# A change to a kernel

A Trainium2 kernel in Tile. Each change is traced through the code before it is run; then its result is given, and at the end why.

## The inputs

From the reference program:

~~~python
D_MODEL = 2048
BATCH = 1
SEQ = 256
DEPTH = 1
N_HEADS = 16
QK_NOPE_DIM = 128
ROPE_DIM = 64
V_HEAD_DIM = 128
Q_LORA_RANK = 512
KV_LORA_RANK = 512
MLA_WIDTH = N_HEADS * V_HEAD_DIM
CONV_WIDTH = D_MODEL
CONV_K = 3
ROPE_THETA = 10000.0
RMS_EPS = 1e-6
BLOCK_Q = 128
IN_SPLIT = [
    Q_LORA_RANK,
    KV_LORA_RANK,
    ROPE_DIM,
    MLA_WIDTH,
    CONV_WIDTH,
    CONV_WIDTH,
    CONV_WIDTH,
    CONV_WIDTH,
    D_MODEL,
    D_MODEL,
]
IN_TOTAL = sum(IN_SPLIT)
kernel_name = "hybrid_mla_shortconv_gated_merge"
_drawn_inputs = setup_inputs
def setup_inputs(seed: int = 0) -> dict:
    key = jax.random.key(seed)
    ks = jax.random.split(key, 16)
    f32 = jnp.float32
    def w(k, shape, fan_in):
        return jax.random.normal(k, shape, f32) * (fan_in ** -0.5)
    def gain(k, n):
        return 1.0 + 0.02 * jax.random.normal(k, (n,), f32)
    x = jax.random.normal(ks[0], (BATCH, SEQ, D_MODEL), f32)
    start = jax.random.randint(ks[1], (BATCH, 1), 0, 1024, dtype=jnp.int32)
    positions = start + jnp.arange(SEQ, dtype=jnp.int32)[None, :]
    return {
        "x": x,
        "positions": positions,
        "pre_norm_g": gain(ks[2], D_MODEL),
        "w_in": w(ks[3], (D_MODEL, IN_TOTAL), D_MODEL),
        "q_a_norm_g": gain(ks[4], Q_LORA_RANK),
        "w_q_b": w(ks[5], (Q_LORA_RANK, N_HEADS * (QK_NOPE_DIM + ROPE_DIM)), Q_LORA_RANK),
        "kv_a_norm_g": gain(ks[6], KV_LORA_RANK),
        "w_kv_b": w(ks[7], (KV_LORA_RANK, N_HEADS * (QK_NOPE_DIM + V_HEAD_DIM)), KV_LORA_RANK),
        "conv_w": w(ks[8], (CONV_K, CONV_WIDTH), CONV_K),
        "w_o_mla": w(ks[9], (MLA_WIDTH, D_MODEL), MLA_WIDTH),
        "w_o_conv": w(ks[10], (CONV_WIDTH, D_MODEL), CONV_WIDTH),
        "w_out": w(ks[11], (D_MODEL, D_MODEL), D_MODEL),
        "post_norm_g": gain(ks[12], D_MODEL),
    }
def setup_inputs(seed=0):
    import zlib
    import numpy as np
    out = dict(_drawn_inputs(seed))
    spreads = {}
    factors = {'q_a_norm_g': 8.0, 'kv_a_norm_g': 8.0, 'post_norm_g': 4.103}
    for name, (base, spread) in spreads.items():
        noise = np.random.default_rng([zlib.crc32(name.encode()), seed]).standard_normal(out[name].shape)
        drawn = base * np.exp(spread * noise) if base else spread * noise
        out[name] = __import__('jax').numpy.asarray(drawn.astype(out[name].dtype))
    for name, factor in factors.items():
        out[name] = (out[name] * factor).astype(out[name].dtype)
    return out
~~~

## The kernel

This version passes the check below. Parts that the changes do not touch are left out, as marked.

~~~python
import math
from contextlib import ExitStack
import numpy as np
import concourse.bass as bass
import concourse.tile as tile
from concourse import mybir
from concourse._compat import with_exitstack
from concourse.masks import make_causal_mask, make_identity
F32 = mybir.dt.float32
F32R = mybir.dt.float32r
I32 = mybir.dt.int32
AF = mybir.ActivationFunctionType
ALU = mybir.AluOpType
PSUM = bass.MemoryType.PSUM
P = 128
S = 256
NT = S // P
D = 2048
KD = D // P
H = 16
DN = 128
DR = 64
DV = 128
R = 512
KR = R // P
HG = 2
NG = H // HG
HV = 4
NV = H // HV
EPS = 1e-6
SCALE = 1.0 / math.sqrt(DN + DR)
MASKED = -3e38
UNIT = 2048
LINE = 32
HALF = UNIT // 2
SQ = S // 4
XW = S + R
PV = {}
_at = 0
for _name, _n in (
    ("pre_g", KD), ("q_g", KR), ("kv_g", KR),
    ("freq", 1), ("sign", 1),
):
    PV[_name] = (_at, _n)
    _at += _n
PV_N = _at
def _two_pi():
    from fractions import Fraction
    return Fraction("6.28318530717958647692528676655900576839433879875021164195")
def _parts_exact(bits, n):
    from fractions import Fraction
    x = _two_pi()
    out = []
    for _ in range(n):
        e = math.frexp(float(x))[1]
        q = Fraction(2) ** (e - bits)
        c = (x / q).__floor__() * q
        out.append(float(c))
        x -= c
    return out
FINE = _parts_exact(9, 7)
COARSE = _parts_exact(16, 3)
_terms = [(2.0**29 * c, 0, c) for c in FINE] + [(2.0**14 * c, 1, c) for c in FINE]
TERMS = [(w, c) for m, w, c in sorted(_terms, reverse=True) if m > 2.0**-29]
@with_exitstack
def tile_layer(ctx: ExitStack, tc: tile.TileContext, xw, x, pos, pvec, post_g, wc, wz, wcv, wkr, wqk, wqr, wv, cwr, wsq, out):
    nc = tc.nc
    def matmul(*a, **kw):
        return tc.keep_in_program_order(nc.tensor.matmul(*a, **kw))
    def transpose(*a):
        return tc.keep_in_program_order(nc.tensor.transpose(*a))
    const = ctx.enter_context(tc.tile_pool(name="const", bufs=1))
    top = ctx.enter_context(tc.tile_pool(name="top", bufs=1, side="right"))
    ssq = top.tile([P, NT, LINE // 2], F32, name="ssq")
    part = top.tile([P, LINE], F32, name="part")[:, :NT]
    row_s = [top.tile([P, LINE], F32, name=f"fss{t}")[:, :1] for t in range(NT)]
    row_r = [top.tile([P, LINE], F32, name=f"frr{t}")[:, :1] for t in range(NT)]
    top.tile([P, 184], F32, name="top_pad")
    wpool = ctx.enter_context(tc.tile_pool(name="wpool", bufs=1))
    psum = ctx.enter_context(tc.tile_pool(name="psum", bufs=1, space=PSUM))
    dram = ctx.enter_context(tc.tile_pool(name="dram", bufs=1, space=bass.MemoryType.DRAM))
    plan = []
    def add(ap, width=UNIT):
        plan.append((ap, width))
        return len(plan) - 1
    u_qa = [add(xw[i], 2 * XW) for i in range(KD // 2)]
    u_ckv = [add(wc[k]) for k in range(4)]
    u_kr = add(wkr, HALF)
    u_gate, u_head, u_grp = [[0] * 4 for _ in range(NV)], [[0] * 4 for _ in range(H)], {}
    made = {h: [] for h in range(H)}
    for h in range(H):
        g, second = divmod(h, HG)
        if g + 1 < NG:
            made[h].append(("a" if second else "r", g + 1))
    first = [("a", 0), ("r", 0), ("v", 0)]
    order = []
    for h in range(H):
        if h % HV == 0:
            order += [("z", 4 * (h // HV) + i) for i in range(2)]
            order += [("v", h // HV)] if h else []
            order += [("z", 4 * (h // HV) + i) for i in range(2, 4)]
        order += (first if h == 0 else []) + [(h, 0), (h, 1), (h, 2)] + made[h] + [(h, 3)]
    for i, j in order:
        if i == "z":
            u_gate[j // 4][j % 4] = add(wz[j // 4, j % 4])
        elif i in ("a", "r", "v"):
            u_grp[i, j] = add({"a": wqk, "r": wqr, "v": wv}[i][j], R if i == "r" else UNIT)
        else:
            u_head[i][j] = add(wcv[i, j])
    u_d = [[[add(wsq[n, c, k]) for k in range(4)] for n in range(4)] for c in range(4)]
    out_order = [(c, k) for c in range(2) for k in range(3)] + [(0, 3), (1, 3)]
    out_order += [(c, k) for c in (2, 3) for k in range(4)]
    u_out = {ck: add(wsq[4, ck[0], ck[1]]) for ck in out_order}
    raws, splits, early = {}, {}, {}
    done = {"raw": 0, "split": 0}
    def load_raw(i):
        ap, w = plan[i]
        t = early.get(i)
        if t is None:
            t = wpool.tile([P, UNIT], F32, name=f"raw{i}", tag="raw", bufs=3)
        cuts = {0: (S, XW, 2 * XW), 1: (0, XW, 2 * XW), 2: (0, XW, 2 * XW)}.get(i, (0, w))
        for a, b in zip(cuts[:-1], cuts[1:]):
            nc.sync.dma_start(out=t[:, a:b], in_=ap[:, a:b])
        raws[i] = t
        if i == u_ckv[1]:
            tc.keep_in_program_order(nc.sync.dma_start(out=x_tok, in_=x))
    def split_unit(i):
        t, w = raws.pop(i), plan[i][1]
        parts = []
        if i == u_kr:
            t = t[:, :w].rearrange("p (k c) -> p k c", k=KD)
            for h in range(2):
                both = wpool.tile([P, HALF], F32R, name=f"whi{i}_{h}", tag="whi", bufs=5)
                both = both[:, :].rearrange("p (k j c) -> p k j c", k=KD // 2, j=2)
                ks = slice(h * KD // 2, (h + 1) * KD // 2)
                split_act(both[:, :, 0], both[:, :, 1], t[:, ks])
                parts.append(both.rearrange("p k j c -> p k (j c)"))
            splits[i] = parts
            return
        if i <= u_qa[-1]:
            hi, lo = (wpool.tile([P, HALF], F32R, name=f"{o}{i}", tag=o, bufs=5) for o in ("whi", "wlo"))
            for j in range(2):
                k, o = 2 * i + j, j * XW
                src = x_first if k == 0 else t[:, o : o + S]
                split_scaled(x_both, src, k)
                split_act(hi[:, j * R : (j + 1) * R], lo[:, j * R : (j + 1) * R], t[:, o + S : o + XW], True)
            splits[i] = [(hi, lo)]
            return
        for h in range(0, w, HALF):
            n = min(HALF, w - h)
            if u_out[3, 0] <= i < u_out[3, 3]:
                hi, lo = (op.tile([P, HALF], F32R, name=f"w{o}{i}_{h}") for o in ("hi", "lo"))
            else:
                hi = wpool.tile([P, HALF], F32R, name=f"whi{i}_{h}", tag="whi", bufs=5)
                lo = wpool.tile([P, HALF], F32R, name=f"wlo{i}_{h}", tag="wlo", bufs=5)
            split_act(hi[:, :n], lo[:, :n], t[:, h : h + n])
            parts.append((hi, lo))
        splits[i] = parts
    def ahead(i, raw=3, split=1):
        while done["raw"] < min(i + raw, len(plan)):
            load_raw(done["raw"])
            done["raw"] += 1
        while done["split"] < min(i + 1 + split, len(plan)):
            while done["raw"] <= done["split"]:
                load_raw(done["raw"])
                done["raw"] += 1
            split_unit(done["split"])
            done["split"] += 1
    def take(i):
        ahead(i)
        parts = splits.pop(i)
        def piece(j, n):
            o = j * n
            h, o = o // HALF, o % HALF
            return parts[h][0][:, o : o + n], parts[h][1][:, o : o + n]
        return piece
    def bank(name, tag="mm", bufs=4):
        return psum.tile([P, 512], F32, name=name, tag=tag, bufs=bufs)
    def product(ps, a, b, first, last):
        (ah, al), (bh, bl) = a, b
        matmul(ps, ah, bh, start=first, stop=False)
        matmul(ps, ah, bl, start=False, stop=False)
        matmul(ps, al, bh, start=False, stop=last)
    def halves(blocks):
        for ps, w, both, first, _ in blocks:
            matmul(ps[:, :], w[0], both, start=first, stop=False)
        for ps, w, both, _, last in blocks:
            matmul(ps[:, :S], w[1], both[:, :S], start=False, stop=last)
    def split_act(hi, lo, src, keep=False):
        a = nc.scalar.activation(hi, src, AF.Copy)
        b = nc.vector.tensor_tensor(lo, src, hi.bitcast(F32), op=ALU.subtract)
        if keep:
            tc.keep_in_program_order(a)
            tc.keep_in_program_order(b)
    pv = const.tile([P, -(-PV_N // LINE) * LINE + S], F32, name="pv")
    nc.scalar.dma_start(out=pv[:, :], in_=pvec)
    x_first = pv[:, -(-PV_N // LINE) * LINE :]
    def col(name, k=0):
        o, _ = PV[name]
        return pv[:, o + k : o + k + 1]
    ident = const.tile([P, P], F32, name="ident")
    make_identity(nc, ident[:, :])
    ones = const.tile([P, P], F32, name="ones")
    nc.gpsimd.memset(ones[:, :], 1.0)
    mhalf = const.tile([P, 1], F32, name="mhalf")
    nc.gpsimd.memset(mhalf[:, :], -0.5)
    hpi = const.tile([P, 1], F32, name="hpi")
    nc.gpsimd.memset(hpi[:, :], math.pi / 2)
    warm = const.tile([P, 1], F32, name="warm")
    nc.scalar.activation(warm[:, :], mhalf[:, :], AF.Sigmoid)
    idle = bank("idle", tag="st", bufs=1)
    for _ in range(9):
        matmul(idle[:, :P], ones[:, :], ones[:, :], start=True, stop=True)
    const.tile([P, LINE - 8 + 112], F32, name="const_pad")
    cos_t = const.tile([P, S], F32, name="cos_t")
    sin_t = const.tile([P, S], F32, name="sin_t")
    r_x = const.tile([P, S], F32, name="r_x")
    r_both = const.tile([P, LINE], F32, name="r_both")
    r_col, r_sq = r_both[:, :NT], r_both[:, NT : 2 * NT]
    main = ctx.enter_context(ExitStack())
    hp = main.enter_context(tc.tile_pool(name="hp", bufs=1))
    x_both = hp.tile([P, KD, 2 * S], F32R, name="x_both")
    fstack = main.enter_context(ExitStack())
    fp = fstack.enter_context(tc.tile_pool(name="fp", bufs=1, side="right"))
    at_f = fp.tile([P, H, S], F32, name="at_f")
    cv_f = fp.tile([P, KD, S], F32, name="cv_f")
    bstack = main.enter_context(ExitStack())
    bp = bstack.enter_context(tc.tile_pool(name="bp", bufs=1, side="right"))
    qa = bp.tile([P, KR, 2 * S], F32R, name="qa")
    ckv = bp.tile([P, KR, 2 * S], F32R, name="ckv")
    kr = bp.tile([P, 2, S], F32R, name="kr")
    mask = bp.tile([P, 3 * P], F32, name="mask")
    nc.gpsimd.memset(mask[:, :], 0.0)
    for o in (0, 2 * P):
        make_causal_mask(nc, mask[:, o : o + P], mask_val=MASKED)
    lat_f = {n: at_f[:, 4 * i : 4 * i + 4, :].rearrange("p (t k) s -> p t (k s)", t=NT) for i, n in enumerate(("qa", "ckv"))}
    kr_f, kr_g = at_f[:, 8, :], at_f[:, 9, :]
    x_tok = cv_f[:, :, :].rearrange("p (t k) s -> p t (k s)", t=NT)
    n = 2 * XW // S
    for i, area in enumerate((cv_f[:, :n, :], cv_f[:, n : 2 * n, :], at_f[:, H - n :, :])):
        early[u_qa[3 + i]] = area.rearrange("p k s -> p (k s)")
    def temp(name, shape=(P, S), dt=F32, bufs=2, tag=None):
        tag, n = tag or name.rstrip("0123456789_"), shape[-1]
        if n % LINE == 0:
            return bp.tile(list(shape), dt, name=name, tag=tag, bufs=bufs)
        return bp.tile([P, -(-n // LINE) * LINE], dt, name=name, tag=tag, bufs=bufs)[:, :n]
    def turned(src, via, n):
        via = via[:, : P * n]
        v = via.rearrange("p (q k x) -> p q k x", q=4, k=n)
        nc.vector.transpose(v.rearrange("p q k x -> p k q x"), src)
        far = dram.tile([P, P * n], F32, name="far", tag=f"far{n}", bufs=4)
        def go():
            f = far[:, :].rearrange("(q y) (i m) -> i y q m", q=4, i=4)
            for i in range(4):
                m = via[32 * i : 32 * i + 32, :].rearrange("y (q m) -> y q m", q=4)
                tc.keep_in_program_order(nc.gpsimd.dma_start(out=f[i], in_=m))
        def come(dst):
            tc.keep_in_program_order(nc.gpsimd.dma_start(out=dst, in_=far[:, :]))
        return go, come
    def by_rows(t, n):
        return t.rearrange("p (i k x) -> p k i x", i=4, k=n)
    def quarters(t):
        return t.rearrange("p k (i x) -> p k i x", i=4)
    def split_scaled(dst, src, k):
        if k == 0:
            a = nc.vector.tensor_scalar(dst[:, k, :S], src, col("pre_g", k), None, op0=ALU.mult)
        else:
            a = nc.scalar.activation(dst[:, k, :S], src, AF.Copy, scale=col("pre_g", k))
        tc.keep_in_program_order(a)
        tc.keep_in_program_order(
            nc.vector.scalar_tensor_tensor(
                dst[:, k, S:], src, col("pre_g", k), dst[:, k, :S].bitcast(F32), op0=ALU.mult, op1=ALU.subtract
            )
        )
    def squares(name, chunks):
        ss = temp(f"ss_{name}", (P, NT), tag="rms_s")
        for t, (src, junk) in enumerate(chunks):
            a = nc.scalar.activation(junk, src, AF.Square, accum_out=ss[:, t : t + 1])
            if name == "x":
                tc.keep_in_program_order(a)
        return ss
    def inverse_root(r, v):
        tc.keep_in_program_order(
            nc.gpsimd.tensor_tensor(r, v, mhalf[:, :].to_broadcast([P, NT]), op=ALU.pow)
        )
# ... lines 286 to 297 left out
    def input_rows(dgs):
        rb = bank("rb", tag="st", bufs=1)
        for t in range(NT):
            matmul(rb[:, t * P : (t + 1) * P], ones[:, :], dgs[t][:, :], start=True, stop=True)
        nc.scalar.activation(r_x[:, :], rb[:, :S], AF.Copy)
    def whole(dst, ps):
        t = temp("half")
        nc.scalar.activation(t[:, :], ps[:, S:], AF.Copy)
        nc.vector.tensor_tensor(dst, ps[:, :S], t[:, :], op=ALU.add)
    def rows(dst):
        nc.vector.tensor_tensor(dst, dst, r_x[:, :], op=ALU.mult)
    def tables():
# ... lines 310 to 314 left out
        y, n1, n2, r = (temp(f"ta_{n}", (P, SQ), bufs=1) for n in "ymnr")
        def scale(*a, **kw):
            tc.keep_in_program_order(nc.gpsimd.tensor_scalar(*a, **kw))
        def minus(*a):
            tc.keep_in_program_order(nc.gpsimd.tensor_tensor(*a, op=ALU.subtract))
        tc.keep_in_program_order(nc.gpsimd.tensor_copy(y[:, :], pi[:, :]))
        scale(r[:, :], y[:, :], col("freq"), None, op0=ALU.mult)
        def less(r, n, c):
            scale(y[:, :], n[:, :], c, None, op0=ALU.mult)
            minus(r[:, :], r[:, :], y[:, :])
# ... lines 325 to 353 left out
    def rope(src, dst):
        a, b = temp("rp_a", bufs=1), temp("rp_b", bufs=1)
        nc.vector.tensor_tensor(a[:, :], src, cos_t[:, :], op=ALU.mult)
        for q in range(4):
            i, o = slice(32 * q, 32 * q + 32), slice(32 * (q ^ 1), 32 * (q ^ 1) + 32)
            nc.vector.tensor_tensor(b[o, :], src[i, :], sin_t[i, :], op=ALU.mult)
        nc.vector.tensor_tensor(dst, a[:, :], b[:, :], op=ALU.add)
    def latent_products(pss, k, w, wk):
        cols = [x_both[:, k, o : o + P] for o in (0, P, S, S + P)]
        wh, wl_ = w(wk, R)
        for i, ws, first, last in ((0, wh, True, False), (2, wh, False, False), (0, wl_, False, True)):
            for t in range(NT):
                matmul(
                    pss[t][:, :], cols[i + t], ws, start=first and k == 0, stop=last and k == KD - 1
                )
    def latent_norm(name, pss):
        f = lat_f[name]
        ss = squares(name, [(pss[t][:, :], f[:, t, :]) for t in range(NT)])
        v, r = temp(f"v_{name}", (P, NT), tag="rms_v"), temp(f"r_{name}", (P, NT), tag="rms_r")
        nc.vector.scalar_tensor_tensor(v[:, :], ss[:, :], 1.0 / R, r_sq[:, :], op0=ALU.mult, op1=ALU.mult)
        nc.vector.tensor_scalar(v[:, :], v[:, :], EPS, None, op0=ALU.add)
        inverse_root(r[:, :], v[:, :])
        nc.vector.tensor_tensor(r[:, :], r[:, :], r_col[:, :], op=ALU.mult)
        for t in range(NT):
            nc.scalar.activation(f[:, t, :], pss[t][:, :], AF.Copy, scale=r[:, t : t + 1])
    def latent_turn(name, both, g, tags):
        f = lat_f[name]
        for j2 in range(2):
# ... lines 382 to 413 left out
    ps = bank("kr")
# ... lines 415 to 422 left out
    def key_rope():
        rows(kr_f)
        rope(kr_f, kr_f)
        split_act(kr[:, 0, :], kr[:, 1, :], kr_f)
    def pair(name, shape, bufs=1):
        return [temp(f"{name}_{n}", shape, F32R, bufs, tag=f"{name}_{n}") for n in ("hi", "lo")]
    groups = {}
    def narrow(names, w, j, src):
        pss = [bank(n) for n in names]
        halves([
            (ps, w((j + i) * KR + k, P), src[:, k, :], k == 0, k == KR - 1)
            for i, ps in enumerate(pss) for k in range(KR)
        ])
        for ps in pss:
            f = temp("f")
            whole(f[:, :], ps)
            yield f
    def group_a(g):
        qn, kn = pair("qn", (P, HG, S)), temp("kn", (P, 2, HG, S), F32R, 1)
        w = take(u_grp["a", g])
        for n, src, hi, lo in (("qn", qa, qn[0], qn[1]), ("kn", ckv, kn[:, 0], kn[:, 1])):
            for j, f in enumerate(narrow([f"{n}{g}_{j}" for j in range(HG)], w, HG * (n == "kn"), src)):
                split_act(hi[:, j, :], lo[:, j, :], f[:, :])
        groups["a", g] = qn, kn
    def group_r(g):
        qr = temp("qr", (P, HG, S), F32R)
        (f,) = narrow([f"qr{g}"], take(u_grp["r", g]), 0, qa)
        rope(f[:, :], f[:, :])
        for j in range(HG):
            own, other = (slice(DR * i, DR * i + DR) for i in (j, 1 - j))
            split_act(qr[own, j, :], qr[other, j, :], f[own, :])
        groups["r", g] = qr
    def group_v(v):
        vv = pair("vv", (P, NT, HV * DV))
        w = take(u_grp["v", v])
        for t in range(NT):
            ps = bank(f"vv{v}_{t}")
            for k in range(KR):
                c = [ckv[:, k, o + t * P : o + (t + 1) * P] for o in (0, S)]
                product(ps[:, :], c, w(k, HV * DV), k == 0, k == KR - 1)
            split_act(vv[0][:, t, :], vv[1][:, t, :], ps[:, :])
        groups["v", v] = vv
    def make(i, j):
        {"a": group_a, "r": group_r, "v": group_v}[i](j)
# ... lines 467 to 471 left out
        mm = matmul
# ... lines 473 to 483 left out
        half = temp("sc_half", (P, P), bufs=1)
# ... lines 485 to 504 left out
        go, come = turned(p[:, :], temp("via", (P, 3 * P), bufs=1), 3)
        go()
        return p, lambda: come(p[:, :])
    def turn(p):
        pt = temp("pt", (P, 2, 3 * P), F32R, 1)
        hi, lo = (pt[:, j : j + 1, :].rearrange("p o (k q) -> p (o k) q", k=3) for j in range(2))
        split_act(quarters(hi), quarters(lo), by_rows(p[:, :], 3), True)
        return pt
# ... lines 513 to 517 left out
        both = o[:, :].rearrange("p (i q) -> p i q", i=2)
        mm = matmul
# ... lines 520 to 523 left out
        at = at_t[:, h // HV, :, :].rearrange("p t (i k x) -> p t i k x", i=4, k=HV)[:, :, :, j, :]
# ... lines 525 to 528 left out
    z_ps = {}
    def quarter(pss, w, i, between=None):
        for t in range(NT):
            if t and between:
                between()
            for k4 in range(4):
                k = 4 * i + k4
                a = [x_both[:, k, o + t * P : o + (t + 1) * P] for o in (0, S)]
                product(pss[t][:, :], a, w(k4, 512), k == 0, k == KD - 1)
    def gates(v, i, between=None):
        if i == 0:
            z_ps["now"] = [bank(f"z{v}_{t}") for t in range(NT)]
        quarter(z_ps["now"], take(u_gate[v][i]), i, between)
    def gates_done(v):
        for t in range(NT):
            ps, g, r = z_ps["now"][t], at_t[:, v, t, :], r_col[:, t : t + 1]
            nc.scalar.activation(g, ps[:, :], AF.Sigmoid, scale=r)
            nc.vector.scalar_tensor_tensor(g, ps[:, :], r, g, op0=ALU.mult, op1=ALU.mult)
    def gates_turn(v, t):
        g = at_t[:, v, t, :]
        go, come = turned(g, temp("cw", (P, 512), bufs=2), 4)
        go()
        return lambda: come(g)
    cv_t = cv_f[:, :, :].rearrange("p (j t k) s -> p j t (k s)", j=4, t=NT)
    cv_ps = {}
    def channels(h, i):
        if i == 0:
            cv_ps["now"] = [bank(f"cv{h}_{t}", tag="cv", bufs=2) for t in range(NT)]
        quarter(cv_ps["now"], take(u_head[h][i]), i)
        if i == 3:
            channels_done(*divmod(h, 4))
# ... lines 560 to 570 left out
    def channels_join(j, t):
        u, w = cv_t[:, j, t, :], cv_w[:, t, :]
        nc.vector.tensor_tensor(u, u, w, op=ALU.mult)
        via = temp("cw", (P, 512), bufs=2) if t else temp("mv2", (P, 512), bufs=1, tag="mv2x")
        go, come = turned(u, via, 4)
        go()
        return lambda: come(u)
    def taps(j, t):
        u, parts = cv_t[:, j, t, :], []
        def bring(dst, src):
            tc.keep_in_program_order(nc.gpsimd.dma_start(out=dst, in_=src))
# ... lines 582 to 589 left out
        def tap(d):
            cw = temp("cw", (P, 512), bufs=2)
            bring(cw[:, :], cwr[2 - d : 3 - d, 512 * j : 512 * (j + 1)].to_broadcast([P, 512]))
            return cw
        def join(dst, a, b, op):
            tc.keep_in_program_order(nc.vector.tensor_tensor(dst, a, b, op=op))
# ... lines 596 to 605 left out
    cv_w = bp.tile([P, NT, 512], F32, name="cv_w")
    tap, coming, ps_by_head = None, [], {}
    def arrive():
        coming.pop(0)()
    def score(h):
        ps_by_head[h], come = scores(h)
        coming.append(come)
    for h in range(H):
        v, at = divmod(h, HV)
# ... lines 615 to 617 left out
                    def turn_keys():
                        latent_turn("ckv", ckv, "kv_g", (("mm", 4), ("mm", 4)))
                        next(table_parts)
# ... lines 621 to 645 left out
        if at == 0:
            coming.append(gates_turn(v, 0))
        else:
            pt = turn(ps_by_head.pop(h - 1))
        channels(h, 1)
        if at == 0:
            arrive()
            coming.append(gates_turn(v, 1))
        else:
            values(h - 1, pt)
        if h == H - 2:
            score(h + 1)
        if at == 2 or h == H - 1:
            next(tap)
        if at and h < H - 1:
            arrive()
        channels(h, 2)
        if at == 0:
            arrive()
            if v:
                coming.append(channels_join(v - 1, 0))
        if at == 2 or h == H - 1:
            next(tap)
        for i in made[h]:
            make(*i)
        if h == H - 1:
            pt = turn(ps_by_head.pop(h))
        channels(h, 3)
        if at == 0:
# ... lines 675 to 680 left out
        if at == 3:
            coming.append(channels_join(v, 1))
        if at == 1:
            tap = taps(v, 1)
            next(tap)
        elif at == 3 and h + 1 < H or h == H - 2:
            tap = taps(v, 0)
            next(tap)
    coming.append(channels_join(3, 0))
    while coming:
        arrive()
    bstack.close()
    cp = main.enter_context(tc.tile_pool(name="cp", bufs=1))
    at_both = cp.tile([P, H, 2 * S], F32R, name="at_both")
    cv_both = cp.tile([P, KD, 2 * S], F32R, name="cv_both")
    dp = main.enter_context(tc.tile_pool(name="dp", bufs=1))
    def split_turned(src, both, c, t):
        ks, ts = slice(4 * c, 4 * c + 4), slice(t * P, (t + 1) * P)
        lo = slice(t * P + S, (t + 1) * P + S)
        split_act(quarters(both[:, ks, ts]), quarters(both[:, ks, lo]), by_rows(src, 4), True)
    def split_branch(i):
        for t in range(NT):
            split_turned(at_t[:, i, t, :], at_both, i, t)
    def split_channels(i):
        j, t = divmod(i, NT)
        split_turned(cv_t[:, j, t, :], cv_both, j, t)
    def tokens(c, n, cols):
        pss = [bank(f"sq{c}_{n}_{t}") for t in range(NT)]
        for kk in range(4):
            w = take(u_d[c][n][kk])
            if c == 0 and n == 0:
                split_branch(kk)
            if c == 0 and n in (1, 2):
                split_channels(4 * (n - 1) + kk)
            for t in range(NT):
                for k4 in range(4):
                    k = 4 * kk + k4
                    a = [cols[:, k, o + t * P : o + (t + 1) * P] for o in (0, S)]
                    product(pss[t][:, :], a, w(k4, 512), k == 0, k == KD - 1)
        return pss
    def wide(name, t, bufs=1):
        return dp.tile([P, 512], F32, name=f"{name}{t}", tag=f"{name}{t}", bufs=bufs)
    def features(c, m, m_both):
        for t in range(NT):
            split_turned(m[t][:, :], m_both, c, t)
    waiting = m_both = None
    for c in range(4):
        gates = []
        for n in range(2):
            pss = tokens(c, n, x_both)
            if waiting is not None:
                features(c - 1, waiting, m_both)
                waiting = None
            sg = []
            for t in range(NT):
                g = wide(f"sg{n}_", t)
                nc.scalar.activation(g[:, :], pss[t][:, :], AF.Sigmoid, scale=r_col[:, t : t + 1])
                sg.append(g)
            gates.append(sg)
        m = gates[0]
        pss = tokens(c, 2, at_both)
        if c == 0:
            fstack.close()
            merged_pool = ctx.enter_context(tc.tile_pool(name="merged_pool", bufs=1, side="right"))
            m_both = merged_pool.tile([P, KD, 2 * S], F32R, name="m_both")
        for t in range(NT):
            nc.vector.tensor_tensor(m[t][:, :], pss[t][:, :], m[t][:, :], op=ALU.mult)
        pss = tokens(c, 3, cv_both)
        steps = []
        for t in range(NT):
            y = gates[1][t]
            nc.vector.tensor_tensor(y[:, :], pss[t][:, :], y[:, :], op=ALU.mult)
            nc.vector.tensor_tensor(m[t][:, :], m[t][:, :], y[:, :], op=ALU.add)
            steps.append(turned(m[t][:, :], y[:, :], 4))
        for go, _ in steps:
            go()
        for t, (_, come) in enumerate(steps):
            come(m[t][:, :])
        waiting = m
    def out_product(ps, t, w, kk):
        ts = slice(t * P, (t + 1) * P)
        for k4 in range(4):
            k = 4 * kk + k4
            product(ps[:, :], (m_both[:, k, ts], m_both[:, k, t * P + S : (t + 1) * P + S]), w(k4, 512), k == 0, k == KD - 1)
    def out_products(pss, w, kk):
        for t in range(NT):
            out_product(pss[t], t, w, kk)
    pss = [[bank(f"out{c}_{t}") for t in range(NT)] for c in range(2)]
    for i, (c, kk) in enumerate(out_order[:3]):
        w = take(u_out[c, kk])
        if i == 2:
            features(3, waiting, m_both)
        out_products(pss[c], w, kk)
    main.close()
    op = ctx.enter_context(tc.tile_pool(name="op", bufs=1))
    xr = op.tile([P, NT, D], F32, name="xr")
    og = op.tile([P, NT, D], F32, name="og")
    gb = op.tile([P, D], F32, name="gb")
    nc.scalar.dma_start(out=gb[:, :], in_=post_g.to_broadcast([P, D]))
    nc.scalar.dma_start(out=xr[:, :, :], in_=x)
    def out_block(c, t, ps):
        cs = slice(512 * c, 512 * c + 512)
        junk = op.tile([P, 512], F32, name=f"junk{c}_{t}", tag="junk", bufs=2)
        nc.scalar.activation(junk[:, :], ps[:, :], AF.Square, accum_out=ssq[:, t, c : c + 1])
        og_now = nc.vector.tensor_tensor(og[:, t, cs], ps[:, :], gb[:, cs], op=ALU.mult)
        if c == 3:
            tc.keep_in_program_order(og_now)
            return row_norm(t)
    last = []
    def row_norm(t):
        ss, rr = row_s[t], row_r[t]
        nc.scalar.activation(ss[:, :], ssq[:, t, 3:4], AF.Sqrt, scale=1.0 / D, bias=part[:, t : t + 1])
        tc.keep_in_program_order(nc.vector.reciprocal(rr[:, :], ss[:, :]))
        return rr
    def finish(t, rr):
        for a, b in ((0, 256), (256, 512), (512, 1024), (1024, 1536), (1536, 2048)):
            cs = slice(a, b)
            nc.vector.scalar_tensor_tensor(
                og[:, t, cs], og[:, t, cs], rr[:, 0:1], xr[:, t, cs], op0=ALU.mult, op1=ALU.add
            )
            nc.sync.dma_start(out=out[t * P : (t + 1) * P, cs], in_=og[:, t, cs])
    for c, kk in out_order[3:6]:
        out_products(pss[c], take(u_out[c, kk]), kk)
    for c in range(3):
        if c == 2:
            pss.append([bank(f"out{c}_{t}") for t in range(NT)])
        for kk in range(4) if c == 2 else (3,):
            out_products(pss[c], take(u_out[c, kk]), kk)
        for t in range(NT):
            out_block(c, t, pss[c][t])
    nc.vector.reduce_sum(part[:, :], ssq[:, :, :3], axis=mybir.AxisListType.X)
    nc.vector.tensor_scalar(part[:, :], part[:, :], 1.0 / D, EPS, op0=ALU.mult, op1=ALU.add)
    pss = [bank(f"out3_{t}") for t in range(NT)]
    for t in range(NT):
        for kk in range(4):
            if t == 0:
                last.append(take(u_out[3, kk]))
            out_product(pss[t], t, last[kk], kk)
        finish(t, out_block(3, t, pss[t]))
def _cols(w):
    k, n = w.shape
    return np.ascontiguousarray(
        w.reshape(k // P, P, n // P, P).transpose(2, 1, 0, 3)
    ).reshape(n // P, P, k)
def _feat(v):
    return v.reshape(-1, P).T
def kernel(x, positions, pre_norm_g, w_in, q_a_norm_g, w_q_b, kv_a_norm_g, w_kv_b,
           conv_w, w_o_mla, w_o_conv, w_out, post_norm_g):
    import concourse.bacc as bacc
    from concourse.bass_utils import run_bass_kernel_spmd
    arr = lambda a: np.asarray(a)
    x, w_in, w_q_b, w_kv_b = arr(x), arr(w_in), arr(w_q_b), arr(w_kv_b)
    conv_w, w_o_mla, w_o_conv, w_out = arr(conv_w), arr(w_o_mla), arr(w_o_conv), arr(w_out)
    x2 = x.reshape(S, D)
    sizes = [R, R, DR, D, D, D, D, D, D, D]
    cuts = np.cumsum([0] + sizes)
    q_a, c_kv, k_r, z, c_in, b_g, c_g, z_c, g_m, g_c = (
        w_in[:, a:b] for a, b in zip(cuts[:-1], cuts[1:])
    )
    wq = w_q_b.reshape(R, H, DN + DR)
    wkv = w_kv_b.reshape(R, H, DN + DV)
    def grouped(w):
        w = _cols(np.ascontiguousarray(w).reshape(R, -1)).reshape(NG, -1, P, R)
        return np.ascontiguousarray(w.transpose(0, 2, 1, 3)).reshape(NG, P, -1)
    wv = np.ascontiguousarray(wkv[:, :, DN:]).reshape(KR, P, NV, HV * DV)
    wv = np.ascontiguousarray(wv.transpose(2, 1, 0, 3)).reshape(NV, P, -1)
    wqk = np.concatenate([grouped(wq[:, :, :DN]), grouped(wkv[:, :, :DN])], axis=2)
    freq = (10000.0 ** (-np.arange(0, DR, 2) / DR)).astype(np.float32)
    pv = np.zeros((P, PV_N), np.float32)
    cols = {
        "pre_g": _feat(arr(pre_norm_g)), "q_g": _feat(arr(q_a_norm_g)), "kv_g": _feat(arr(kv_a_norm_g)),
        "freq": np.tile(freq, 4)[:, None],
        "sign": np.repeat(np.array([1, -1, 1, -1], np.float32), 32)[:, None],
    }
    for name, (o, n) in PV.items():
        pv[:, o : o + n] = cols[name]
    xt = x2.T.reshape(KD, P, S)
    arrays = {
        "xw": np.concatenate([xt, q_a.reshape(KD, P, R)], axis=2).reshape(
            KD // 2, 2, P, XW
        ).transpose(0, 2, 1, 3).reshape(KD // 2, P, 2 * XW),
        "x": np.ascontiguousarray(x2.reshape(NT, P, D).transpose(1, 0, 2)),
        "pos": arr(positions).reshape(1, S),
        "pvec": np.concatenate([pv, np.zeros((P, -PV_N % LINE), np.float32), xt[0]], axis=1),
        "post_g": arr(post_norm_g).reshape(1, D),
        "wc": c_kv.reshape(4, 4, P, R).transpose(0, 2, 1, 3).reshape(4, P, UNIT),
        "wz": z.reshape(4, 4, P, 4, 512).transpose(3, 0, 2, 1, 4).reshape(4, 4, P, UNIT),
        "wcv": np.stack([
            w.reshape(4, 4, P, 4, 512).transpose(3, 0, 2, 1, 4).reshape(4, 4, P, UNIT)
            for w in (c_g, c_in, z_c, b_g)
        ], axis=1).reshape(H, 4, P, UNIT),
        "wkr": np.ascontiguousarray(k_r.reshape(KD, P, DR).transpose(1, 0, 2)).reshape(P, KD * DR),
        "wqk": np.ascontiguousarray(wqk),
        "wqr": grouped(wq[:, :, DN:]),
        "wv": wv,
        "cwr": np.ascontiguousarray(conv_w),
        "wsq": np.stack([
            w.reshape(4, 4, P, 4, 512).transpose(3, 0, 2, 1, 4).reshape(4, 4, P, UNIT)
            for w in (g_m, g_c, w_o_mla, w_o_conv, w_out)
        ]),
    }
    nc = bacc.Bacc("TRN2", target_bir_lowering=False, num_devices=1)
    ins, args = {}, []
    for name, a in arrays.items():
        ins[f"{name}_dram"] = a
        args.append(
            nc.dram_tensor(f"{name}_dram", a.shape, mybir.dt.from_np(a.dtype), kind="ExternalInput").ap()
        )
    args.append(nc.dram_tensor("out_dram", (S, D), F32, kind="ExternalOutput").ap())
    with tile.TileContext(nc, schedule_with_timeline_sim=True) as tc:
        tile_layer(tc, *args)
    r = run_bass_kernel_spmd(nc, [ins], core_ids=[0])
    return r.results[0]["out_dram"].reshape(1, S, D)
~~~

## The check

Each version is built for the chip and then run in the instruction-level simulator with its race detector on. The run must end, and the outputs must be finite and agree with the reference within bounds. A version can fail by a data race, a semaphore race, a deadlock, NaN or inf, wrong values, a read of memory that it has not written, or a refusal by the build. The simulator fills memory that was never written with NaN and refuses most reads of bytes that still belong to an earlier tile. Tile gives a tile its slot at its first write; tiles of one tag take their slots in the order in which the code first writes them, while other ready work may be reordered; a deadlock over slots is found when the kernel is built.

## Change 1, to the kernel above

~~~diff
--- before.py
+++ after.py
@@ -35,6 +35,8 @@
 HALF = UNIT // 2
 SQ = S // 4
 XW = S + R
+PAIRS = 3
+STEP = 4
 PV = {}
 _at = 0
 for _name, _n in (
@@ -63,7 +65,7 @@
 _terms = [(2.0**29 * c, 0, c) for c in FINE] + [(2.0**14 * c, 1, c) for c in FINE]
 TERMS = [(w, c) for m, w, c in sorted(_terms, reverse=True) if m > 2.0**-29]
 @with_exitstack
-def tile_layer(ctx: ExitStack, tc: tile.TileContext, xw, x, pos, pvec, post_g, wc, wz, wcv, wkr, wqk, wqr, wv, cwr, wsq, out):
+def tile_layer(ctx: ExitStack, tc: tile.TileContext, xw, x, pos, pvec, post_g, wc, wz, wcv, wkr, wqk, wqr, wv, cwr, wsq, wg, out):
     nc = tc.nc
     def matmul(*a, **kw):
         return tc.keep_in_program_order(nc.tensor.matmul(*a, **kw))
@@ -80,8 +82,8 @@
     psum = ctx.enter_context(tc.tile_pool(name="psum", bufs=1, space=PSUM))
     dram = ctx.enter_context(tc.tile_pool(name="dram", bufs=1, space=bass.MemoryType.DRAM))
     plan = []
-    def add(ap, width=UNIT):
-        plan.append((ap, width))
+    def add(ap, width=UNIT, kind="half"):
+        plan.append((ap, width, kind))
         return len(plan) - 1
     u_qa = [add(xw[i], 2 * XW) for i in range(KD // 2)]
     u_ckv = [add(wc[k]) for k in range(4)]
@@ -107,14 +109,16 @@
             u_grp[i, j] = add({"a": wqk, "r": wqr, "v": wv}[i][j], R if i == "r" else UNIT)
         else:
             u_head[i][j] = add(wcv[i, j])
-    u_d = [[[add(wsq[n, c, k]) for k in range(4)] for n in range(4)] for c in range(4)]
+    kinds = gate_kinds()
+    u_g = [[add(wg[n, b, i], kind=kinds[n, b][i][0]) for i in range(KD // 2)] for n in range(2) for b in range(2)]
+    u_d = [[[add(wsq[n, c, k], kind="whole") for k in range(4)] for c in range(4)] for n in range(2)]
     out_order = [(c, k) for c in range(2) for k in range(3)] + [(0, 3), (1, 3)]
     out_order += [(c, k) for c in (2, 3) for k in range(4)]
-    u_out = {ck: add(wsq[4, ck[0], ck[1]]) for ck in out_order}
+    u_out = {ck: add(wsq[2, ck[0], ck[1]], kind="whole") for ck in out_order}
     raws, splits, early = {}, {}, {}
     done = {"raw": 0, "split": 0}
     def load_raw(i):
-        ap, w = plan[i]
+        ap, w, _ = plan[i]
         t = early.get(i)
         if t is None:
             t = wpool.tile([P, UNIT], F32, name=f"raw{i}", tag="raw", bufs=3)
@@ -124,38 +128,57 @@
         raws[i] = t
         if i == u_ckv[1]:
             tc.keep_in_program_order(nc.sync.dma_start(out=x_tok, in_=x))
+    def slot(i, both=True):
+        hi = wpool.tile([P, UNIT], F32R, name=f"whi{i}", tag="whi", bufs=3)
+        return hi, wpool.tile([P, UNIT], F32R, name=f"wlo{i}", tag="wlo", bufs=3) if both else None
     def split_unit(i):
-        t, w = raws.pop(i), plan[i][1]
-        parts = []
+        t, (_, w, kind) = raws.pop(i), plan[i]
         if i == u_kr:
             t = t[:, :w].rearrange("p (k c) -> p k c", k=KD)
+            both, parts = slot(i, False)[0], []
             for h in range(2):
-                both = wpool.tile([P, HALF], F32R, name=f"whi{i}_{h}", tag="whi", bufs=5)
-                both = both[:, :].rearrange("p (k j c) -> p k j c", k=KD // 2, j=2)
-                ks = slice(h * KD // 2, (h + 1) * KD // 2)
-                split_act(both[:, :, 0], both[:, :, 1], t[:, ks])
-                parts.append(both.rearrange("p k j c -> p k (j c)"))
+                part = both[:, h * HALF : (h + 1) * HALF].rearrange("p (k j c) -> p k j c", k=KD // 2, j=2)
+                split_act(part[:, :, 0], part[:, :, 1], t[:, h * KD // 2 : (h + 1) * KD // 2])
+                parts.append(part.rearrange("p k j c -> p k (j c)"))
             splits[i] = parts
             return
         if i <= u_qa[-1]:
-            hi, lo = (wpool.tile([P, HALF], F32R, name=f"{o}{i}", tag=o, bufs=5) for o in ("whi", "wlo"))
+            hi, lo = slot(i)
             for j in range(2):
                 k, o = 2 * i + j, j * XW
                 src = x_first if k == 0 else t[:, o : o + S]
                 split_scaled(x_both, src, k)
                 split_act(hi[:, j * R : (j + 1) * R], lo[:, j * R : (j + 1) * R], t[:, o + S : o + XW], True)
-            splits[i] = [(hi, lo)]
+            splits[i] = hi, lo
             return
-        for h in range(0, w, HALF):
-            n = min(HALF, w - h)
-            if u_out[3, 0] <= i < u_out[3, 3]:
-                hi, lo = (op.tile([P, HALF], F32R, name=f"w{o}{i}_{h}") for o in ("hi", "lo"))
-            else:
-                hi = wpool.tile([P, HALF], F32R, name=f"whi{i}_{h}", tag="whi", bufs=5)
-                lo = wpool.tile([P, HALF], F32R, name=f"wlo{i}_{h}", tag="wlo", bufs=5)
-            split_act(hi[:, :n], lo[:, :n], t[:, h : h + n])
-            parts.append((hi, lo))
-        splits[i] = parts
+        if u_out[3, 0] <= i < u_out[3, 3]:
+            hi, lo = (op.tile([P, UNIT], F32R, name=f"w{o}{i}") for o in ("hi", "lo"))
+        else:
+            hi, lo = slot(i)
+        if kind == "pair":
+            splits[i] = split_pair(i, t, hi, lo)
+            return
+        n = HALF if kind == "half" else UNIT
+        for h in range(0, w, n):
+            e = min(h + n, w)
+            split_act(hi[:, h:e], lo[:, h:e], t[:, h:e])
+        splits[i] = hi, lo
+    def split_pair(i, t, hi, lo):
+        raw = t[:, :].rearrange("p (b c) -> p b c", b=4)
+        tf = d1.tile([P, 3, 512], F32, name=f"tf{i}", tag="tf", bufs=1)
+        thi, tlo = (d1.tile([P, 3, 512], F32R, name=f"t{o}{i}", tag=f"t{o}", bufs=1) for o in ("hi", "lo"))
+        tt = nc.vector.tensor_tensor
+        tt(tf[:, :2], raw[:, 1:3], raw[:, 0:1].to_broadcast([P, 2, 512]), op=ALU.subtract)
+        tt(raw[:, 0], raw[:, 2], tf[:, 0], op=ALU.add)
+        tt(tf[:, 2], raw[:, 3], raw[:, 0], op=ALU.subtract)
+        split_act(hi[:, :], lo[:, :], t[:, :])
+        split_act(thi[:, :, :], tlo[:, :, :], tf[:, :, :])
+        w = {}
+        for n, b in ((6, 0), (1, 1), (3, 2), (2, 3)):
+            w[n] = [a[:, b * 512 : (b + 1) * 512] for a in (hi, lo)]
+        for n, b in ((5, 0), (7, 1), (4, 2)):
+            w[n] = [a[:, b] for a in (thi, tlo)]
+        return w
     def ahead(i, raw=3, split=1):
         while done["raw"] < min(i + raw, len(plan)):
             load_raw(done["raw"])
@@ -169,10 +192,10 @@
     def take(i):
         ahead(i)
         parts = splits.pop(i)
+        if isinstance(parts, dict):
+            return parts
         def piece(j, n):
-            o = j * n
-            h, o = o // HALF, o % HALF
-            return parts[h][0][:, o : o + n], parts[h][1][:, o : o + n]
+            return tuple(a[:, j * n : (j + 1) * n] for a in parts)
         return piece
     def bank(name, tag="mm", bufs=4):
         return psum.tile([P, 512], F32, name=name, tag=tag, bufs=bufs)
@@ -218,7 +241,7 @@
     r_both = const.tile([P, LINE], F32, name="r_both")
     r_col, r_sq = r_both[:, :NT], r_both[:, NT : 2 * NT]
     main = ctx.enter_context(ExitStack())
-    hp = main.enter_context(tc.tile_pool(name="hp", bufs=1))
+    hp = ctx.enter_context(tc.tile_pool(name="hp", bufs=1))
     x_both = hp.tile([P, KD, 2 * S], F32R, name="x_both")
     fstack = main.enter_context(ExitStack())
     fp = fstack.enter_context(tc.tile_pool(name="fp", bufs=1, side="right"))
@@ -690,10 +713,11 @@
     while coming:
         arrive()
     bstack.close()
-    cp = main.enter_context(tc.tile_pool(name="cp", bufs=1))
-    at_both = cp.tile([P, H, 2 * S], F32R, name="at_both")
-    cv_both = cp.tile([P, KD, 2 * S], F32R, name="cv_both")
-    dp = main.enter_context(tc.tile_pool(name="dp", bufs=1))
+    sgp = main.enter_context(tc.tile_pool(name="sgp", bufs=1))
+    sg = sgp.tile([P, 2, NT, D], F32, name="sg")
+    dstack = main.enter_context(ExitStack())
+    d1 = dstack.enter_context(tc.tile_pool(name="d1", bufs=1))
+    at_both = m_both = x_both
     def split_turned(src, both, c, t):
         ks, ts = slice(4 * c, 4 * c + 4), slice(t * P, (t + 1) * P)
         lo = slice(t * P + S, (t + 1) * P + S)
@@ -704,58 +728,118 @@
     def split_channels(i):
         j, t = divmod(i, NT)
         split_turned(cv_t[:, j, t, :], cv_both, j, t)
+    xs = d1.tile([P, 4, PAIRS, 2, P], F32R, name="xs")
+    def token_sums():
+        both = x_both[:, :, :].bitcast(F32).rearrange("p (g k) c -> p g k c", k=STEP)[:, :2, :PAIRS]
+        xf = d1.tile([P, 2, PAIRS, S], F32, name="xf", tag="tf", bufs=1)
+        s = d1.tile([P, 4, PAIRS, P], F32, name="xsf", tag="thi", bufs=1)
+        tt = nc.vector.tensor_tensor
+        for g in range(2):
+            tt(xf[:, g], both[:, g, :, :S], both[:, g, :, S:], op=ALU.add)
+        a = [[xf[:, g, :, t * P : (t + 1) * P] for g in range(2)] for t in range(NT)]
+        tt(s[:, 0], a[1][0], a[1][1], op=ALU.add)
+        tt(s[:, 1], s[:, 0], a[0][0], op=ALU.subtract)
+        tt(s[:, 2], a[0][0], a[1][0], op=ALU.subtract)
+        tt(s[:, 3], a[0][1], s[:, 1], op=ALU.subtract)
+        for i in range(4):
+            split_act(xs[:, i, :, 0], xs[:, i, :, 1], s[:, i])
+    def side(n, j):
+        i = {5: 0, 6: 1, 7: 2, 3: 3}.get(n)
+        if i is not None:
+            return [xs[:, i, j, h] for h in range(2)]
+        k, t = {1: (j, 0), 2: (j + STEP, 0), 4: (j + STEP, 1)}[n]
+        return [x_both[:, k, o + t * P : o + (t + 1) * P] for o in (0, S)]
+    def wide(name):
+        return d1.tile([P, 512], F32, name=name, tag=name, bufs=1)
+    TAGS = {7: ("mm", 4), 5: ("mm", 4), 1: ("mm", 4), 6: ("mm", 4), 4: ("cv", 2), 2: ("cv", 2), 3: ("st", 1), 0: ("o", 1)}
+    def gate_block(n, b, last):
+        units, kinds = u_g[2 * n + b], gate_kinds()[n, b]
+        ps = {m: bank(f"g{n}{b}_{m}", *TAGS[m]) for m in TAGS}
+        begun = set()
+        ends = {}
+        for i, (kind, _) in enumerate(kinds):
+            for m in TAGS if kind == "pair" else ():
+                ends[m] = i
+            for m in (2, 3, 4, 0) if kind == "whole" else ():
+                ends[m] = i
+        last_pair = max(i for i, (kind, _) in enumerate(kinds) if kind == "pair")
+        def add_to(m, a, w, i, end):
+            product(ps[m][:, :], a, w, m not in begun, end and ends[m] == i)
+            begun.add(m)
+        for i, (kind, ks) in enumerate(kinds):
+            if last:
+                for v in {6: (0, 1), 7: (2,)}.get(i, ()):
+                    split_branch(v)
+            w = take(units[i])
+            if kind == "pair":
+                for m in TAGS:
+                    if m:
+                        add_to(m, side(m, ks[0]), w[m], i, True)
+            else:
+                for m, t, half in ((2, 0, 0), (3, 0, 1), (4, 1, 0), (0, 1, 1)):
+                    for j, k in enumerate(ks):
+                        a = [x_both[:, k, o + t * P : o + (t + 1) * P] for o in (0, S)]
+                        add_to(m, a, w(2 * j + half, 512), i, j == len(ks) - 1)
+            if n == b == i == 0:
+                token_sums()
+            if i == last_pair:
+                p1, p5 = wide("p1"), wide("p5")
+                u = d1.tile([P, 3, 512], F32, name="u", tag="u", bufs=1)
+                nc.scalar.activation(p1[:, :], ps[1][:, :], AF.Copy)
+                nc.scalar.activation(p5[:, :], ps[5][:, :], AF.Copy)
+                tt = nc.vector.tensor_tensor
+                tt(u[:, 0], ps[6][:, :], p1[:, :], op=ALU.add)
+                tt(u[:, 2], ps[7][:, :], u[:, 0], op=ALU.add)
+                tt(u[:, :2], u[:, 0::2], p5[:, :].rearrange("p (o c) -> p o c", o=1).to_broadcast([P, 2, 512]), op=ALU.subtract)
+        for m, t, half, other in ((2, 0, 0, p1[:, :]), (3, 0, 1, u[:, 0]), (4, 1, 0, u[:, 2]), (0, 1, 1, u[:, 1])):
+            o = 1024 * b + 512 * half
+            g = sg[:, n, t, o : o + 512]
+            tt(g, ps[m][:, :], other, op=ALU.add)
+            nc.scalar.activation(g, g, AF.Sigmoid, scale=r_col[:, t : t + 1])
+    for n in range(2):
+        for b in range(2):
+            gate_block(n, b, n == b == 1)
+    split_branch(3)
+    dstack.close()
+    cvp = main.enter_context(tc.tile_pool(name="cvp", bufs=1))
+    cv_both = cvp.tile([P, KD, 2 * S], F32R, name="cv_both")
     def tokens(c, n, cols):
         pss = [bank(f"sq{c}_{n}_{t}") for t in range(NT)]
         for kk in range(4):
-            w = take(u_d[c][n][kk])
-            if c == 0 and n == 0:
-                split_branch(kk)
-            if c == 0 and n in (1, 2):
-                split_channels(4 * (n - 1) + kk)
+            w = take(u_d[n][c][kk])
+            if n == 0 and c < 2:
+                split_channels(4 * c + kk)
             for t in range(NT):
                 for k4 in range(4):
                     k = 4 * kk + k4
                     a = [cols[:, k, o + t * P : o + (t + 1) * P] for o in (0, S)]
                     product(pss[t][:, :], a, w(k4, 512), k == 0, k == KD - 1)
         return pss
-    def wide(name, t, bufs=1):
-        return dp.tile([P, 512], F32, name=f"{name}{t}", tag=f"{name}{t}", bufs=bufs)
     def features(c, m, m_both):
         for t in range(NT):
-            split_turned(m[t][:, :], m_both, c, t)
-    waiting = m_both = None
+            split_turned(m[t], m_both, c, t)
+    def merged(n, c):
+        return [sg[:, n, t, 512 * c : 512 * c + 512] for t in range(NT)]
     for c in range(4):
-        gates = []
-        for n in range(2):
-            pss = tokens(c, n, x_both)
-            if waiting is not None:
-                features(c - 1, waiting, m_both)
-                waiting = None
-            sg = []
-            for t in range(NT):
-                g = wide(f"sg{n}_", t)
-                nc.scalar.activation(g[:, :], pss[t][:, :], AF.Sigmoid, scale=r_col[:, t : t + 1])
-                sg.append(g)
-            gates.append(sg)
-        m = gates[0]
-        pss = tokens(c, 2, at_both)
-        if c == 0:
+        pss = tokens(c, 0, at_both)
+        if c == 1:
             fstack.close()
-            merged_pool = ctx.enter_context(tc.tile_pool(name="merged_pool", bufs=1, side="right"))
-            m_both = merged_pool.tile([P, KD, 2 * S], F32R, name="m_both")
-        for t in range(NT):
-            nc.vector.tensor_tensor(m[t][:, :], pss[t][:, :], m[t][:, :], op=ALU.mult)
-        pss = tokens(c, 3, cv_both)
-        steps = []
-        for t in range(NT):
-            y = gates[1][t]
-            nc.vector.tensor_tensor(y[:, :], pss[t][:, :], y[:, :], op=ALU.mult)
-            nc.vector.tensor_tensor(m[t][:, :], m[t][:, :], y[:, :], op=ALU.add)
-            steps.append(turned(m[t][:, :], y[:, :], 4))
+        for t, m in enumerate(merged(0, c)):
+            nc.vector.tensor_tensor(m, pss[t][:, :], m, op=ALU.mult)
+    waiting = None
+    for c in range(4):
+        pss = tokens(c, 1, cv_both)
+        if waiting is not None:
+            features(c - 1, waiting, m_both)
+        m, ys, steps = merged(0, c), merged(1, c), []
+        for t, y in enumerate(ys):
+            nc.vector.tensor_tensor(y, pss[t][:, :], y, op=ALU.mult)
+            nc.vector.tensor_tensor(m[t], m[t], y, op=ALU.add)
+            steps.append(turned(m[t], y, 4))
         for go, _ in steps:
             go()
         for t, (_, come) in enumerate(steps):
-            come(m[t][:, :])
+            come(m[t])
         waiting = m
     def out_product(ps, t, w, kk):
         ts = slice(t * P, (t + 1) * P)
@@ -817,11 +901,26 @@
                 last.append(take(u_out[3, kk]))
             out_product(pss[t], t, last[kk], kk)
         finish(t, out_block(3, t, pss[t]))
+def gate_kinds():
+    pairs = [("pair", (k, k + STEP)) for k in range(PAIRS)]
+    paired = {k for _, ks in pairs for k in ks}
+    rest = [k for k in range(KD) if k not in paired]
+    plain = [("whole", ks) for ks in zip(rest[::2], rest[1::2])]
+    alternate = []
+    for i, pair in enumerate(pairs):
+        alternate += [pair, plain[i]]
+    alternate += plain[PAIRS:]
+    late = [plain[-1]] + [u for u in alternate if u != plain[-1]]
+    return {(n, b): late if n == b == 0 else alternate for n in range(2) for b in range(2)}
 def _cols(w):
     k, n = w.shape
     return np.ascontiguousarray(
         w.reshape(k // P, P, n // P, P).transpose(2, 1, 0, 3)
     ).reshape(n // P, P, k)
+def _gate_unit(w, kind, ks):
+    a, b = (w[k] for k in ks)
+    order = ((a, 1), (a, 0), (b, 1), (b, 0)) if kind == "pair" else ((a, 0), (a, 1), (b, 0), (b, 1))
+    return np.concatenate([m[:, half] for m, half in order], axis=1)
 def _feat(v):
     return v.reshape(-1, P).T
 def kernel(x, positions, pre_norm_g, w_in, q_a_norm_g, w_q_b, kv_a_norm_g, w_kv_b,
@@ -855,6 +954,7 @@
     for name, (o, n) in PV.items():
         pv[:, o : o + n] = cols[name]
     xt = x2.T.reshape(KD, P, S)
+    kinds = gate_kinds()
     arrays = {
         "xw": np.concatenate([xt, q_a.reshape(KD, P, R)], axis=2).reshape(
             KD // 2, 2, P, XW
@@ -876,10 +976,14 @@
         "cwr": np.ascontiguousarray(conv_w),
         "wsq": np.stack([
             w.reshape(4, 4, P, 4, 512).transpose(3, 0, 2, 1, 4).reshape(4, 4, P, UNIT)
-            for w in (g_m, g_c, w_o_mla, w_o_conv, w_out)
+            for w in (w_o_mla, w_o_conv, w_out)
         ]),
+        "wg": np.stack([
+            np.stack([_gate_unit(w.reshape(KD, P, 2, 2, 512)[:, :, b], *u) for u in kinds[n, b]])
+            for n, w in enumerate((g_m, g_c)) for b in range(2)
+        ]).reshape(2, 2, KD // 2, P, UNIT),
     }
-    nc = bacc.Bacc("TRN2", target_bir_lowering=False, num_devices=1)
+    nc = bacc.Bacc("TRN2", target_bir_lowering=False, num_devices=1, dynamic_dma_scratch_size=4096)
     ins, args = {}, []
     for name, a in arrays.items():
         ins[f"{name}_dram"] = a
~~~

### Trace

1. The diff, in order.
 - Constants `PAIRS = 3`, `STEP = 4`; new argument `wg`; `plan` entries gain a kind.
 - Units: `u_g` holds 4 blocks × 8 units; `u_d` is reordered as [n][c]; `wsq` shrinks to three matrices.
 - `wpool`: tags `whi`/`wlo` go from 5 × 4 KiB to 3 × 8 KiB each. `split_unit` is rewritten and `split_pair` is new, with `d1` tags `tf`, `thi`, `tlo`, bufs=1.
 - `take` returns a dict for pair units.
 - `hp` now belongs to `ctx`; `at_both = m_both = x_both`; pools `sgp`, `d1`, `cvp` replace `cp`, `dp`, `merged_pool`.
 - `token_sums`, `side`, `gate_block` are new; PSUM tags are mm 4, cv 2, st 1, o 1.
 - Tail loops use `sg`; host helpers `gate_kinds`, `_gate_unit`; `dynamic_dma_scratch_size=4096`.

2. Unit order. `paired` = {0,1,2,4,5,6}; `rest` = 3,7,8..15; `plain` = (3,7),(8,9),(10,11),(12,13),(14,15). `alternate` is pair(0,4),(3,7),pair(1,5),(8,9),pair(2,6),(10,11),(12,13),(14,15), which is 8 units = KD // 2. For n=b=0, `late` puts (14,15) first, so its unit 1 is pair(0,4). Host and device both read `gate_kinds`, so contents and order agree.

3. Is `d1` defined when the first pair is split? The last head take is (15,3). `ahead` splits while `done["split"] < min(i + 1 + split, ...)`, one unit beyond i. That is `u_g[0][0]`, a whole unit, which needs only `wpool`. The first pair is split in `take(units[0])` of the first gate block, after `d1` is opened. The name is bound, which is what `late` provides.

4. Algebra of a pair. Host blocks are B0=a1, B1=a0, B2=b1, B3=b0, with a=k and b=k+4. `tf0` = a0−a1 = −T1; `tf1` = b1−a1 = T3; block 0 becomes b1+a0−a1 = T2; `tf2` = b0−T2 = −T4. The sums are S1 = A21+A22, S2 = S1−A11, S3 = A11−A21, S4 = A12−S2. Products: 1 = A11·a0, 2 = A12·b0, 3 = S4·b1, 4 = −A22·T4, 5 = −S1·T1, 6 = S2·T2, 7 = S3·T3. Then `u[:,0]` = P1+P6 and `u[:,2]` adds P7; subtracting p5 restores +S1·T1 for the two right-half outputs. The four outputs match the two-by-two product. Values close.

5. PSUM accumulation: does each bank start once? `begun` gives start on the first product to each bank, and `ends[m]` the last unit using it. Bank 0 gets no pair product, but whole units write it. Eight banks are used: 7,5,1,6 on mm; 4,2 on cv; 3 on st; 0 on o. Each group has its own bank, so no group clears another's `has_written` bits. Whether "o" is an older tag lies in `values`, partly left out.

6. Space in the gate phase, in bytes. wpool 3×8192×3 = 73728; x_both 32768; fp 32768; sg 32768; d1 = 6144×3 + 12288 (xs) + 2048×2 + 6144 (u) = 40960. Subtotal 212992. const is about 6400 and top about 1536: total 220928. The Trainium skill's SBUF page gives 224 KiB active less the descriptor scratch; if the new argument leaves 4 KiB of scratch, 225280 remain, and this fits by 4352. After `dstack.close()`, cv_both takes 32768 in place of 40960, so it falls. Closed on that reading.

7. First gate block, n=b=0, i=0. `w = take(units[0])` calls `ahead`. Unit 0 is already split, so the loop splits unit 1, the pair, now. In code order `split_pair` allocates and writes `tf{i}` (tag `tf`), then `thi{i}` and `tlo{i}` through `split_act(thi[:, :, :], tlo[:, :, :], tf[:, :, :])`. Next come the whole unit's products to banks 2,3,4,0, and then `if n == b == i == 0: token_sums()`.

8. Slots in `token_sums`. `xf` has `tag="tf", bufs=1`: it needs the pair's `tf` released. The last readers of `tf` are the activation and subtraction of the split, which depend on raw data only, so that slot comes free. `s` is `name="xsf", tag="thi", bufs=1`: it needs the pair's `thi` released. Who reads `thi` last?

9. Readers of `thi`. The subtraction in the split reads it. The returned dict also keeps it: `for n, b in ((5, 0), (7, 1), (4, 2)): w[n] = [a[:, b] for a in (thi, tlo)]`. Those operands are read by matmuls at i=1, `add_to(m, side(m, ks[0]), w[m], i, True)`, for m = 7, 5 and 4. The slot is held until those three products have run.

10. What do they wait for? m=7 is first in `TAGS`, and `side(7, 0)` returns `xs[:, 2, 0, h]`; m=5 returns `xs[:, 0, 0, h]`. `xs` is written only by `split_act(xs[:, i, :, 0], xs[:, i, :, 1], s[:, i])`, from `s`. Hence `s` needs the `thi` slot, the slot needs products 7 and 5, and products 7 and 5 need `xs`, which needs `s`.

11. Could scheduling break the circle? It would require `s` to be written before `thi{i}`. Tiles of one tag are first written in code order, and `split_pair` comes before `token_sums`. There is one buffer, so no second slot. Product 4 reads `x_both` rather than `xs`, but it also follows 7 and 5, since `matmul` keeps program order. The cycle stands on every schedule.

12. Remaining places, briefly. In the last block `split_branch(0)` and `(1)` at i=6 overwrite chunks 0..7, used last at i=4; `split_branch(2)` at i=7 overwrites 8..11, used last at i=5; `split_branch(3)` follows all units. Tile's write-after-read tracking orders these against the matmuls. `features` writes `m_both` (= `x_both`) after all four `tokens(c, 0, at_both)`. `fstack.close()` at c=1 follows the eighth `split_channels`. These close. VectorE additions from PSUM take one PSUM input each, as the Trainium skill's PSUM page requires.

13. Weighing. Algebra, banks, the byte sum and the aliasing of `x_both` hold. The one fault is the `thi` tag shared by `xsf` and the first pair's high part: a closed wait cycle, independent of schedule, to be found when slots are assigned at build. The forecast is a deadlock.

Verdict before the run: it deadlocks (chance of passing: 4 in 100).

### Result

The version deadlocked.

~~~text
DeadlockException: Deadlock detected!
Tile raw119_5505 (needed by I-5506, InstDMACopy from kernel.py::127) is waiting for a slot of tag 'raw' of pool 'wpool' (bufs=3); all of that tag's slots are held by raw116_5413, raw117_5440, raw118_5478.
Tile xsf_5398 (needed by I-5403, InstTensorTensor from kernel.py::742) is waiting for a slot of tag 'thi' of pool 'd1' (bufs=1); all of that tag's slots are held by thi114_5364.
Tile tf116_5444 (needed by I-5447, InstTensorTensor from kernel.py::171) is waiting for a slot of tag 'tf' of pool 'd1' (bufs=1); all of that tag's slots are held by xf_5397.
If the tiles on a line above must be live at the same time, raise bufs= for their tag or give some of them another tag.
  line 994, in kernel: with tile.TileContext(nc, schedule_with_timeline_sim=True) as tc:
~~~

## Trying a fix

Steps 8 to 11 found this. Message: `xsf_5398` waits for tag 'thi', held by `thi114_5364`, unit 114, the first pair. The `tf116` and `raw119` lines follow from it, since `xf_5397` awaits `xsf`. Tag `u` offers an equal 6144-byte slot, first needed after the last pair.

~~~diff
--- before.py
+++ after.py
@@ -733,5 +733,5 @@
         both = x_both[:, :, :].bitcast(F32).rearrange("p (g k) c -> p g k c", k=STEP)[:, :2, :PAIRS]
         xf = d1.tile([P, 2, PAIRS, S], F32, name="xf", tag="tf", bufs=1)
-        s = d1.tile([P, 4, PAIRS, P], F32, name="xsf", tag="thi", bufs=1)
+        s = d1.tile([P, 4, PAIRS, P], F32, name="xsf", tag="u", bufs=1)
         tt = nc.vector.tensor_tensor
         for g in range(2):
~~~

`xsf` becomes the first tile of tag `u`, so it waits for no pair. Its splits fill `xs`, products 7, 5 and 4 run and free `thi114`; `xf` is freed too, so `tf116` and then `raw119` proceed. The first block's `u` comes later and needs only `xsf` released. Both shapes take 6144 bytes, so step 6's total stays. The remaining risk is a fault hidden so far: the scratch reserve, or an older user of tag 'o' in left-out lines. Chance of passing: 85 in 100.

The patched version passed the check.

The pass confirms that the wait on tag `thi` was the fault and that step 6's total and tag "o" fit the build; it was not run on a chip. The patch cures the fault and gives up no part of the change. It adds no wait: the first `u` write already follows products that read `xs`. "waits for no pair" holds for the slot alone: its input `xf` waits for unit 114's `tf`. A tag of its own would exceed step 6's margin.

## Why change 1 failed

The deciding rule comes from `bufs=1` on a shared tag and the stated slot order of one tag: the later tile waits for every reader of the earlier one, so no such reader may need what the later tile produces.

Before the change there was no such borrower: the gates multiplied `x_both` directly, with no sums to prepare and no pair operands to hold.

On a chip. The build stops while the instructions are being ordered, so no program exists and nothing reaches a chip.

The trace in hindsight. Steps 9 to 11 decided it, and they hold. Step 6 assumed 4 KiB of scratch, and step 5 left tag "o" open because `values` is partly left out. The repair changes one tag and leaves the size of `d1` as it was, so the patched version's pass settles that both fit the build.

To carry over. When a new temporary borrows a `bufs=1` tag, list which tile of that tag is written first, counting splits that run one unit ahead. Check that no reader of that earlier tile needs anything computed from the borrower.
